# A change to a kernel

A Trainium2 kernel in Tile. Each change is traced through the code before it is run; then its result is given, and at the end why.

## The inputs

From the reference program:

~~~python
D_MODEL = 1024
BATCH = 1
SEQ = 512
DEPTH = 1
DEC_BATCH = 1
DEC_SEQ = 64
PAST_LEN = 256
CHUNK = 64
ML_HEADS = 4
ML_DHEAD = D_MODEL // ML_HEADS
ML_WIDTH = ML_HEADS * ML_DHEAD
CONV_W = 4
ATT_HEADS = 16
ATT_DHEAD = D_MODEL // ATT_HEADS
ATT_WIDTH = ATT_HEADS * ATT_DHEAD
BAND_CHUNKS = 8
MAX_REL = 128
D_FF = ((8 * D_MODEL) // 3 + 127) // 128 * 128
ALPHA = (2.0 * DEPTH) ** 0.25
BETA = (8.0 * DEPTH) ** -0.25
LN_EPS = 1e-5
NEG_INF = -1e30
SEG_SIZES = (ML_WIDTH,) * 4 + (ML_HEADS,) * 2 + (ATT_WIDTH,) * 3 + (D_MODEL,) * 2
SPLIT_IDX = [int(s) for s in np.cumsum(SEG_SIZES)[:-1]]
IN_WIDTH = int(sum(SEG_SIZES))
kernel_name = 'hybrid_streaming_mlstm_bandattn_step'
~~~

The reference program's inputs, by name, type and shape:

~~~text
x_prompt: float32 [1, 512, 1024]
x_sample: float32 [1, 64, 1024]
state_ml_conv: float32 [1, 1, 3, 2048]
state_ml_C: float32 [1, 1, 4, 256, 256]
state_ml_n: float32 [1, 1, 4, 256]
state_ml_m: float32 [1, 1, 4]
cache_att_k: float32 [1, 1, 256, 16, 64]
cache_att_v: float32 [1, 1, 256, 16, 64]
w_in: float32 [1, 1024, 9224]
b_ml_i: float32 [1, 4]
b_ml_f: float32 [1, 4]
ml_conv_w: float32 [1, 4, 2048]
ml_conv_b: float32 [1, 2048]
ml_norm_g: float32 [1, 1024]
att_rel_bias: float32 [1, 16, 257]
w_ml_proj: float32 [1, 1024, 1024]
w_att_proj: float32 [1, 1024, 1024]
w_out: float32 [1, 1024, 1024]
ffn1_w_gu: float32 [1, 1024, 5632]
ffn1_w_down: float32 [1, 2816, 1024]
ffn2_w_gu: float32 [1, 1024, 5632]
ffn2_w_down: float32 [1, 2816, 1024]
ln1_g: float32 [1, 1024]
ln1_b: float32 [1, 1024]
ln2_g: float32 [1, 1024]
ln2_b: float32 [1, 1024]
ln3_g: float32 [1, 1024]
ln3_b: float32 [1, 1024]
~~~

## The kernel

This version passes the check below. Parts that the changes do not touch are left out, as marked.

~~~python
import heapq
from collections import deque
from contextlib import ExitStack
import concourse.bass as bass
import concourse.tile as tile
from concourse import mybir
from concourse.masks import make_identity
from concourse._compat import with_exitstack
F32 = mybir.dt.float32
F32R = mybir.dt.float32r
I32 = mybir.dt.int32
AF = mybir.ActivationFunctionType
ALU = mybir.AluOpType
PSUM = bass.MemoryType.PSUM
P = 128
NP_ = 512
NS = 64
T = NP_ + NS
D = 1024
KT = D // P
FF = 2816
FT = FF // P
HALVES_ = ((0, 256), (256, 320)), ((0, 320), (320, 256))
BLOCK2, BLOCK3 = (0, 128), (0, 128, 192)
BLOCKS_ = (BLOCK2, BLOCK3), (BLOCK3, BLOCK2)
NPAST = 256
ALPHA = 2.0 ** 0.25
EPS = 1e-5
NEG = -1e30
C_LN = 0
# ... lines 31 to 35 left out
class Order:
    def __init__(self):
        self.now = 0.0
        self.heap = []
        self.seq = 0
        self.bg = deque()
        self.bg_t = 0.0
# ... lines 43 to 45 left out
    def pop(self):
        t, _, fn = heapq.heappop(self.heap)
        self.now = max(self.now, t)
        fn()
    def tick(self):
        while self.heap and self.heap[0][0] <= self.now:
            self.pop()
        while self.bg and self.bg_t <= self.now:
            self.bg_t = self.now + self.bg[0][0]
            if next(self.bg[0][1], self) is self:
                self.bg.popleft()
    def force(self, cond):
        while not cond():
            if self.heap:
                self.pop()
            elif next(self.bg[0][1], self) is self:
                self.bg.popleft()
    def drain(self):
        while self.heap:
            self.pop()
@with_exitstack
def tile_layer(ctx: ExitStack, tc: tile.TileContext, ins, outs):
    nc = tc.nc
    PE, ACT, DVE, POOL, SP = nc.tensor, nc.scalar, nc.vector, nc.gpsimd, nc.sync
    ctx.enter_context(tc.manual_schedule(engines={mybir.EngineType.PE}))
    od = Order()
    HALVES, BLOCKS = list(HALVES_[0]), list(BLOCKS_[0])
    later = od.later
    const = ctx.enter_context(tc.tile_pool(name="const", bufs=1))
    wpool = ctx.enter_context(tc.tile_pool(name="wpool", bufs=2))
    slots = ctx.enter_context(tc.tile_pool(name="slots", bufs=24))
    psum = ctx.enter_context(tc.tile_pool(name="psum", bufs=4, space=PSUM))
    uid = [0]
    def hot(off):
        def wrap(fn):
            def run(*a, **k):
                with tc.high_priority(offset=off):
                    return fn(*a, **k)
            return run
        return wrap
    def nm(s):
        uid[0] += 1
        return f"{s}_{uid[0]}"
    def slot(dt, pool=None, tag="s", **kw):
        return (pool or slots).tile([P, T], dt, tag=tag, name=nm(tag), **kw)
    def bank(tag="aux"):
        return psum.tile([P, 512], F32, tag=tag, name=nm(tag))
    def f(ap):
        return ap.bitcast(F32)
# ... lines 95 to 102 stand in the diff
        mm(ps, wh, xh, start, False)
        mm(ps, wh, xl, False, False)
        mm(ps, wl, xh, False, stop)
    def transpose(out, in_, idn):
        PE.transpose(out, in_, idn)
        od.now += 110
    def act(out, in_, func=AF.Copy, **kw):
        ACT.activation(out, in_, func, **kw)
    def tt(out, a, b, op, eng=None):
        return (eng or DVE).tensor_tensor(out, a, b, op=op)
    def stt(out, a, s, b, op0, op1):
        DVE.scalar_tensor_tensor(out=out, in0=a, scalar=s, in1=b, op0=op0, op1=op1)
    def ts(out, a, s1, s2, op0, op1=None, eng=None):
        kw = {} if op1 is None else {"op1": op1}
        (eng or DVE).tensor_scalar(out=out, in0=a, scalar1=s1, scalar2=s2, op0=op0, **kw)
    def pround(out, in_):
        ts(out, in_, 1.0, 0.0, ALU.mult, ALU.add, eng=POOL)
    NWB = 4
# ... lines 121 to 126 stand in the diff
    CPF = (4, 5, 6, 7)
# ... lines 128 to 134 stand in the diff
        while True:
            c = wst["conv"]
            if wst["dma"] < min(len(plan), c + 2):
                i = wst["dma"]
                raws[i] = wpool.tile([P, 1024], F32, tag="wr", name=nm("wr"), bufs=2)
                src = plan[i][1]
# ... lines 141 to 147 stand in the diff
                if plan[c][0] == "if":
                    r3 = raw[:, :n].rearrange("p (k c) -> p k c", c=64)
                    h3 = hi.rearrange("p (k c) -> p k c", c=P)
                    act(h3[:, :, 0:64], r3)
                    tt(h3[:, :, 64:128], r3, f(h3[:, :, 0:64]), ALU.subtract)
                    parts[c] = (hi, None)
                else:
                    lo = wpool.tile([P, 1024], F32R, tag="wl", name=nm("wl"), bufs=NWB)
                    step = n if plan[c][0] not in PIECES else 512
                    for a in range(0, n, step):
                        act(hi[:, a:a + step], raw[:, a:a + step])
                        tt(lo[:, a:a + step], raw[:, a:a + step], f(hi[:, a:a + step]), ALU.subtract,
                           POOL if plan[c][0] in ON_POOL else DVE)
                    parts[c] = (hi, lo)
                wst["conv"] += 1
                continue
            return
    def take(key):
        c = wst["taken"]
        assert plan[c][0] == key, (plan[c][0], key)
        wst["taken"] += 1
        if wst["conv"] <= c:
            pump(1)
        assert c in parts
        later(300, pump)
        return c
    def done(c):
        del parts[c]
        wst["done"] += 1
        later(50, pump)
    NORMAL = (((0,), (0,)), ((0,), (1,)))
# ... lines 179 to 183 left out
    class Act:
        def __init__(self, parts_=None):
            self.p = parts_ or []
            self.ready = None
        def get(self, k, hf):
            if self.ready is not None:
                od.force(lambda: (k, hf) in self.ready)
            return self.p[k]
    def gemm(tiles, xs, cbs, passes=NORMAL, tags=None):
        ids = {}
        pss = {}
        last = {}
        for p, (tl, _) in enumerate(passes):
            for t in tl:
                last[t] = p
        for p, (tl, hl) in enumerate(passes):
            nch = len(tiles[tl[0]])
            k0 = 0
            for c in range(nch):
                for t in tl:
                    if (t, c) not in ids:
                        ids[t, c] = take(tiles[t][c][0])
                nk = tiles[tl[0]][c][1]
                for i in range(nk):
                    k = k0 + i
                    ww = slice(i * P, (i + 1) * P)
                    st, sp = k == 0, c == nch - 1 and i == nk - 1
                    for t in tl:
                        wh, wl = parts[ids[t, c]]
                        for hf in hl:
                            if (t, hf) not in pss:
                                pss[t, hf] = bank(tags[t] if tags else "mm")
                            xh, xl = xs.get(k, hf)
                            o = pss[t, hf][:, :HALVES[hf][1]]
                            mm(o, wh[:, ww], hs(xh, hf), st, False)
                            mm(o, wh[:, ww], hs(xl, hf), False, sp and wl is None)
                            if wl is not None:
                                mm(o, wl[:, ww], hs(xh, hf), False, sp)
                            od.tick()
                for t in tl:
                    if last[t] == p:
                        done(ids[t, c])
                k0 += nk
            for t in tl:
                for hf in hl:
                    cbs[t](hf, pss[t, hf][:, :HALVES[hf][1]])
    def one(key):
# ... lines 231 to 240 stand in the diff
    def plan_in(cols_):
        for c in cols_:
            plan.append((("in", c), w_in[c]))
    plan_ffn(1)
    plan_in((48, 40, 32))
    plan.append(("if", ins["w_if"]))
    for j in range(1, KT):
        plan_in((48 + j, 40 + j, 32 + j))
    plan_in(range(64, 72))
    plan += [(("ap", j), ins["w_ap"][j]) for j in range(KT)]
    for h in range(4):
        plan_in((8 + 2 * h, 9 + 2 * h, 2 * h, 2 * h + 1, 24 + 2 * h, 25 + 2 * h, 16 + 2 * h, 17 + 2 * h))
    plan_in(range(56, 64))
# ... lines 254 to 270 stand in the diff
        load_x(0, k0)
        SP.dma_start(w0[:, 1, ww], ins["w_gu1"][FT, :, ww])
    for k0 in range(0, KT, 2):
        load_x(1, k0)
    cols = const.tile([P, NCOL], F32, name="cols")
    SP.dma_start(cols, ins["cols"])
    one_ = const.tile([P, P], F32, name="one")
    POOL.memset(one_, 1.0)
    ident = const.tile([P, P], F32, name="ident")
    make_identity(nc, ident)
    ones_r = const.tile([P, P], F32R, name="ones_r")
    act(ones_r, one_, scale=1.0 / P)
    mhalf = const.tile([P, 8], F32, name="mhalf")
    POOL.memset(mhalf, -0.5)
    ones_d = const.tile([P, P], F32, name="ones_d")
    POOL.memset(ones_d, 1.0 / D)
    onec = const.tile([P, 1], F32, name="onec")
    POOL.memset(onec, 1.0 / D)
    def ccol(i):
        return cols[:, i:i + 1]
    idle = bank()
    for _ in range(WARM):
# ... lines 293 to 300 stand in the diff
            hi, lo = parts[c]
            act(hi[:, ww], w0[:, c, ww])
            tt(lo[:, ww], w0[:, c, ww], f(hi)[:, ww], ALU.subtract)
            if c < 2:
                split_x(0, k0 + c)
    for k in range(KT):
        split_x(1, k)
    first.close()
    def rsqrt_cols(pool, v, n, tag):
# ... lines 310 to 317 stand in the diff
            self.d = {}
            self.d0 = None
            self.out = Act([None] * KT)
            self.out.ready = set()
            self.prepared = set()
        def cb(self, j):
            return lambda hf, ps: self.collect(j, hf, ps)
        def half(self, j, hf):
            if j not in self.d:
                self.d[j] = slot(F32)
            return hs(self.d[j], hf)
        def residual(self, j, hf):
            dh = self.half(j, hf)
            xh, xl = self.xs.p[j]
            stt(dh, hs(f(xh), hf), self.scale, hs(self.c0, hf), ALU.mult, ALU.subtract)
            stt(dh, hs(f(xl), hf), self.scale, dh, ALU.mult, ALU.add)
            self.prepared.add((j, hf))
        def collect(self, j, hf, ps):
            dh = self.half(j, hf)
            if j == 0:
                xh, xl = self.xs.p[j]
                stt(dh, hs(f(xh), hf), self.scale, ps, ALU.mult, ALU.add)
                stt(dh, hs(f(xl), hf), self.scale, dh, ALU.mult, ALU.add)
                self.prepared.add((j, hf))
                later(2380, lambda: self.shift(hf, dh))
            else:
                od.force(lambda: (j, hf) in self.prepared)
                with tc.high_priority(offset=HOT):
                    tt(dh, ps, dh, ALU.add)
                    self.moments(j, hf, dh)
                if j < KT - 1:
                    self.residual(j + 1, hf)
        def shift(self, hf, dh):
            if self.d0 is None:
                self.d0 = slot(F32R)
            n = HALVES[hf][1]
            cp = bank()
            dr = hs(self.d0, hf)
            act(dr, dh)
            mm(cp[:, :n], ones_r, dr, True, True)
            act(hs(self.c0, hf), cp[:, :n])
            tt(dh, dh, hs(self.c0, hf), ALU.subtract)
            act(hs(self.s1, hf), dh)
            act(hs(self.s2, hf), dh, AF.Square)
            self.residual(1, hf)
        def moments(self, j, hf, dh):
            s1, s2 = hs(self.s1, hf), hs(self.s2, hf)
            sq = self.lp.tile([P, 320], F32, tag="sq", name=nm("sq"), bufs=2)[:, :HALVES[hf][1]]
            act(sq, dh, AF.Square)
            tt(s1, s1, dh, ALU.add)
            tt(s2, s2, sq, ALU.add)
            if j == KT - 1:
                later(L_STATS, lambda: self.stats(hf))
        def sums(self, hf, st, q, s):
            for i, t0 in enumerate(BLOCKS[hf]):
                c = 3 * q + i
                mm(st[:, c:c + 1], s[:, t0:t0 + P], onec, True, True)
        def stats(self, hf):
            lp = self.lp
            s1, s2 = hs(self.s1, hf), hs(self.s2, hf)
            n, nb = HALVES[hf][1], len(BLOCKS[hf])
            st, bc = bank(), bank()[:, :n]
            self.sums(hf, st, 0, s1)
            mm(bc, ones_d, s1, True, True)
            self.sums(hf, st, 1, s2)
            with tc.high_priority(offset=HOT):
                var = lp.tile([P, 3], F32, tag="var", name=nm("var"), bufs=2)[:, :nb]
                m2 = lp.tile([P, 3], F32, tag="m2", name=nm("m2"), bufs=2)[:, :nb]
                act(m2, st[:, 0:nb], AF.Square)
                stt(var, st[:, 3:3 + nb], self.eps, m2, ALU.add, ALU.subtract)
                rs, power = rsqrt_cols(lp, var, nb, f"rs{hf}")
                dg = lp.tile([P, 320], F32, tag="sq", name=nm("dg"), bufs=2)[:, :n]
                tt(dg[:, 0:2 * P].rearrange("p (b c) -> p b c", c=P), ident.unsqueeze(1).to_broadcast([P, 2, P]),
                   rs[:, 0:2].unsqueeze(2).to_broadcast([P, 2, P]), ALU.mult)
                if nb == 3:
                    ts(dg[:, 2 * P:], ident[:, 64:], rs[:, 2:3], None, ALU.mult)
            later(L_MEAN, lambda: self.centre(hf, bc, power))
            later(L_SPREAD, lambda: self.spread(hf, dg))
        def centre(self, hf, bc, power):
            mb = hs(self.c0, hf)
            act(mb, bc)
            with tc.issue_after(power.ins):
                for j in range(KT):
                    dh = hs(self.d[j], hf)
                    tt(dh, dh, mb, ALU.subtract, POOL if j in (CPF if self.final is not None and hf else CP) else DVE)
        def spread(self, hf, dg):
            rb = bank()[:, :HALVES[hf][1]]
            mm(rb, one_, dg, True, True)
            for j in range(KT):
                later(860 * j, lambda j=j: self.apply(j, hf, rb))
        def apply(self, j, hf, rb):
            if (j, 1) not in self.prepared:
                later(300, lambda: self.apply(j, hf, rb))
                return
            t0, n = HALVES[hf]
            dh = hs(self.d[j], hf)
            g = ccol(C_LN + self.gi * 16 + j)
            b_ = ccol(C_LN + self.gi * 16 + 8 + j)
            stt(dh, dh, g, rb, ALU.mult, ALU.mult)
            if self.final is None:
# ... lines 418 to 425 stand in the diff
                SP.dma_start(self.final[:, j, t0:t0 + n], dh)
            else:
                if j % 2 == 0:
                    self.pair = slot(F32)[:, :2 * n].rearrange("p (a c) -> p a c", a=2)
                act(self.pair[:, j % 2, :], dh, AF.Identity, bias=b_)
                if j % 2:
                    SP.dma_start(self.final[:, j - 1:j + 1, t0:t0 + n], self.pair)
        def close(self):
            if self.final is None:
                od.force(lambda: len(self.out.ready) == 2 * KT)
# ... lines 436 to 480 stand in the diff
    mr = gp.tile([64, T + 66], F32R, name="mr")
    sel = gp.tile([64, 4], F32R, name="sel")
    scol = gp.tile([4, 8], F32, name="scol")
    tcol = gp.tile([P, 5, 12], F32, name="tcol")
    tstack = ExitStack()
    tp = tstack.enter_context(tc.tile_pool(name="gtmp", bufs=1, side="right", reuse_waits="tile"))
    rows = tp.tile([P, T], F32, name="rows")
    mw = tp.tile([64, T + 66], F32, name="mw")
    mrow, wd = mw[0:4, 0:T], mw[0:4, T:]
    li, fx, t2, t3 = (tp.tile([4, T], F32, name=s) for s in ("li", "fx", "t2", "t3"))
    t1 = rows[0:4, :]
    z4 = gp.tile([4, 1], F32, name="z4")
    SP.dma_start(scol[:, 0:4], ins["gcol"])
    POOL.memset(z4, 0.0)
    POOL.memset(rows, 0.0)
    POOL.memset(mw, 0.0)
    tt(sel, ident[0:64, 0:4], ident[0:64, 32:36], ALU.add)
    POOL.memset(tcol[:, 4, :], 1.0)
    gdone, behind = [], []
    vf0, kf0, qf0 = (slot(F32, tp, t) for t in ("vf0", "kf0", "qf0"))
    def gate_cb(hf, ps):
        for dst, tmp, p0, bc in ((li, t1, 0, 0), (fx, t2, 32, 1)):
            act(hs(dst, hf), ps[p0:p0 + 4])
            act(hs(tmp, hf), ps[64 + p0:64 + p0 + 4])
            stt(hs(dst, hf), hs(dst, hf), scol[:, bc:bc + 1], hs(tmp, hf), ALU.add, ALU.add)
    def gate_rows():
        with tc.issue_after(behind[-1].ins):
            stt(t1, fx, -1.0, fx, ALU.mult, ALU.max)
        yield None
        yield act(t1, t1, AF.Exp, scale=-1.0)
        yield ts(t2, t1, 2.0, None, ALU.add)
        for a in range(0, T, 144):
            yield DVE.reciprocal(t2[:, a:a + 144], t2[:, a:a + 144])
        yield tt(t1, t1, t2, ALU.mult)
        yield tt(t2, t1, t1, ALU.mult)
        yield ts(t3, t2, 1.0 / 15, None, ALU.mult)
        for c in (13, 11, 9, 7, 5, 3):
            yield stt(t3, t3, 1.0 / c, t2, ALU.add, ALU.mult)
        yield stt(t3, t3, 1.0, t1, ALU.add, ALU.mult)
        yield ts(t3, t3, 2.0, None, ALU.mult)
        yield stt(t3, fx, 0.0, t3, ALU.min, ALU.subtract)
        bcum, arow, mt = t2, t1, t3
        for a, b in ((0, NP_), (NP_, T)):
            yield DVE.tensor_tensor_scan(out=bcum[:, a:b], data0=z4.to_broadcast([4, b - a]), data1=t3[:, a:b], initial=0.0,
                                         op0=ALU.add, op1=ALU.add)
        yield tt(arow, li, bcum, ALU.subtract)
        yield DVE.tensor_tensor_scan(out=mrow[:, :NP_], data0=z4.to_broadcast([4, NP_]), data1=arow[:, :NP_], initial=0.0,
                                     op0=ALU.add, op1=ALU.max)
        yield DVE.tensor_tensor_scan(out=mrow[:, NP_:], data0=z4.to_broadcast([4, NS]), data1=arow[:, NP_:],
                                     initial=scol[:, 2:3], op0=ALU.add, op1=ALU.max)
        yield tt(mt, bcum, mrow, ALU.add)
        SP.dma_start(outs["m"][:, 0:1], mt[:, NP_ - 1:NP_])
        SP.dma_start(outs["m"][:, 1:2], mt[:, T - 1:T])
        for i, (a, b) in enumerate(((0, NP_), (NP_, T))):
            ts(scol[:, 4 + i:5 + i], mrow[:, b - 1:b], -1.0, None, ALU.mult)
            yield act(rows[32:36, a:b], arow[:, a:b], AF.Exp, bias=scol[:, 4 + i:5 + i])
        yield act(rows[64:68, :], mt, AF.Exp, scale=-1.0)
        yield act(wd[:, 0:64], mrow[:, NP_:], AF.Exp, bias=scol[:, 2:3], scale=-1.0)
        yield act(wd[:, 64:65], mrow[:, T - 1:T], AF.Exp, bias=scol[:, 2:3], scale=-1.0)
        yield act(mr, mw)
        yield tt(mr[32:36, :], mw[0:4, :], f(mr[0:4, :]), ALU.subtract)
        for _ in range(6):
            yield None
        for b in range(5):
            w = min(P, T - b * P)
            ps = bank()
# ... lines 547 to 558 left out
    def out_cb(t, key, j):
        def cb(hf, ps):
            act(hs(t, hf), ps)
            if hf == 1:
                SP.dma_start(outs[key][:, j, :], t)
        return cb
    def att_qkv(j):
        ap_ = apool[0]
        st = {}
        def bias():
# ... lines 569 to 585 left out
        def v_tr():
            for b0, nb in ((0, 4), (4, 1)):
# ... lines 588 to 593 left out
                hi = vc[:w, b0:b0 + nb, :, 0:64].rearrange("p b e c -> p (b e) c")
                lo = vc[:w, b0:b0 + nb, :, 64:128].rearrange("p b e c -> p (b e) c")
# ... lines 596 to 637 left out
    def att_core(j, st):
# ... lines 639 to 643 left out
        def softmax(sc, mx, w, then):
# ... lines 645 to 647 left out
            def scale():
# ... lines 649 to 681 left out
        def values(e):
# ... lines 683 to 687 left out
            tmp = ap_.tile([P, 512], F32, tag="sc", name=nm("tmp"), bufs=6)[0:64, :]
# ... lines 689 to 732 left out
    opool.append(ostack.enter_context(tc.tile_pool(name="op", bufs=8, reuse_waits="tile")))
    apool[0] = astack.enter_context(tc.tile_pool(name="att", bufs=1, reuse_waits="tile"))
# ... lines 735 to 740 left out
    for j in range(KT):
# ... lines 742 to 744 left out
        if j == 3:
            od.drain()
            astack.close()
            ospool = tc.tile_pool(name="os", bufs=16, reuse_waits="tile")
# ... lines 749 to 751 left out
            def os_split():
                for o_ in OT:
                    hi, lo = slot(F32R, osp, "os"), slot(F32R, osp, "os")
# ... lines 755 to 772 left out
    hp = hstack.enter_context(tc.tile_pool(name="hp", bufs=8, reuse_waits="tile"))
    HF = []
    mstack = ExitStack()
    mp = mstack.enter_context(tc.tile_pool(name="ml", bufs=1, reuse_waits="tile"))
# ... lines 777 to 790 left out
    def conv_start(ct):
        R = mp.tile([P, LR], F32, tag="R", name=nm("R"))
        def cb(hf, ps):
            if hf == 0:
                POOL.memset(R[:, 0:3], 0.0)
                POOL.tensor_copy(R[:, 515:518], cols[:, C_HIST + 3 * ct:C_HIST + 3 * ct + 3])
                act(R[:, 3:259], ps)
            else:
                act(R[:, 259:515], ps[:, :256])
                act(R[:, 518:582], ps[:, 256:320])
                POOL.tensor_copy(conv_st[:, ct, 0:3], R[:, 512:515])
                POOL.tensor_copy(conv_st[:, ct, 3:6], R[:, 579:582])
        return R, cb
    def conv_rest(R, ct, scale, tail=None):
# ... lines 805 to 811 left out
        hi, lo = slot(F32R, mp, "qk", bufs=8), slot(F32R, mp, "qk", bufs=8)
# ... lines 813 to 830 left out
    def ml_qkov(h, early):
# ... lines 832 to 835 left out
        for e in range(2):
            ct = 8 + 2 * h + e
            R, cb = conv_start(ct)
            gemm(one(("in", ct)), H, [cb])
            kf, hi, lo = conv_rest(R, ct, 1.0 / 16)
            st["k"].append((hi, lo))
            ce = slice(e * P, (e + 1) * P)
            def k_sink(b0, nb, w, v4, ce=ce):
                for b in range(nb):
                    ws = tcol[:w, b0 + b, 4 + h:5 + h]
# ... lines 846 to 849 left out
        for e in range(2):
            ct = 2 * h + e
            R, cb = conv_start(ct)
            gemm(one(("in", ct)), H, [cb])
            _, hi, lo = conv_rest(R, ct, 1.0, qtail[:, e, :])
# ... lines 855 to 923 left out
    def ml_late(h, st):
        W, (ch, cl), (kwh, kwl), wdb, qs_ = st["W"], st["C"], st["kw"], st["wdb"], st["qs"]
        hf_ = mp.tile([P, 5, 258], F32, tag="hf", name=nm("hf"))
        mv = mp.tile([P, 5, 2], F32, tag="mv", name=nm("mv"))
        dn = mp.tile([P, 5, 2], F32, tag="dn", name=nm("dn"))
# ... lines 929 to 959 left out
        def norm():
# ... lines 961 to 969 left out
            rs, _ = rsqrt_cols(mp, var, 5, "mrs")
# ... lines 971 to 976 left out
        def back(e):
# ... lines 978 to 983 left out
            tt(og[:, :NP_], pt, og[:, :NP_], ALU.mult)
            tt(og[:, NP_:], pt2[:, :NS], og[:, NP_:], ALU.mult)
            HF.append(og)
# ... lines 987 to 1001 left out
    mg = Act()
    sg = {}
    pend = []
    for j in range(2):
        gemm(one(("in", 56 + j)), H, [lambda hf, ps, j=j: pend.append((j, hf, ps))])
    od.drain()
    SP.dma_start(outs["conv"], conv_st)
    mstack.close()
    rstack = ExitStack()
    mgp = rstack.enter_context(tc.tile_pool(name="mg", bufs=16, side="right", reuse_waits="tile"))
    hts = ExitStack()
    htp = hts.enter_context(tc.tile_pool(name="ht", bufs=16, side="right", reuse_waits="tile"))
    gmp = hts.enter_context(tc.tile_pool(name="gm", bufs=8, reuse_waits="tile"))
    for j in range(2):
        sg[j] = slot(F32, gmp, "sg")
    for j, hf, ps in pend:
        act(hs(sg[j], hf), ps, AF.Sigmoid)
    HT = Act()
    def ht_split():
        for o in HF:
            hi, lo = slot(F32R, htp, "H"), slot(F32R, htp, "H")
            act(hi, o)
            yield tt(lo, o, f(hi), ALU.subtract)
            HT.p.append((hi, lo))
    od.bg.append((1300, ht_split()))
    for j in range(2, KT):
        s = sg[j] = slot(F32, gmp, "sg")
        gemm(one(("in", 56 + j)), H, [lambda hf, ps, s=s: act(hs(s, hf), ps, AF.Sigmoid)])
    od.force(lambda: len(HT.p) == KT)
    def mp_cb(j):
        def cb(hf, ps):
            s, m = hs(sg[j], hf), hs(matt[j], hf)
            tt(s, s, ps, ALU.mult)
            tt(m, m, s, ALU.add, POOL)
            if len(mg.p) <= j:
                mg.p.append((slot(F32R, mgp, "mg"), slot(F32R, mgp, "mg")))
            hi, lo = mg.p[j]
            act(hs(hi, hf), m)
            tt(hs(lo, hf), m, hs(f(hi), hf), ALU.subtract)
        return cb
    for j in range(KT):
        gemm(one(("mp", j)), HT, [mp_cb(j)])
# ... lines 1044 to 1056 stand in the diff
def kernel(**inputs):
    import numpy as np
    import concourse.bacc as bacc
    from concourse.bass_utils import run_bass_kernel_spmd
    a = {k: np.asarray(v) for k, v in inputs.items()}
    def wtiles(w):
        k, n = w.shape
        return np.ascontiguousarray(w.reshape(k // P, P, n // P, P).transpose(2, 1, 0, 3)).reshape(n // P, P, k)
    def colvec(v):
        return v.reshape(-1, P).T
    x = np.concatenate([a["x_prompt"][0], a["x_sample"][0]], axis=0)
    w_in = a["w_in"][0]
    w_if = np.zeros((P, KT, 64), np.float32)
    w_if[:, :, 0:4] = w_in[:, 4096:4100].reshape(KT, P, 4).transpose(1, 0, 2)
    w_if[:, :, 32:36] = w_in[:, 4100:4104].reshape(KT, P, 4).transpose(1, 0, 2)
    cols = np.zeros((P, NCOL), np.float32)
    for i in range(3):
        cols[:, C_LN + 16 * i:C_LN + 16 * i + 8] = colvec(a[f"ln{i + 1}_g"][0])
        cols[:, C_LN + 16 * i + 8:C_LN + 16 * i + 16] = colvec(a[f"ln{i + 1}_b"][0])
# ... lines 1076 to 1088 left out
    arrays = {
        "xT": np.ascontiguousarray(x.T.reshape(KT, P, T).transpose(1, 0, 2)),
# ... lines 1091 to 1097 left out
        "w_if": w_if.reshape(P, KT * 64),
# ... lines 1099 to 1102 left out
        "kpastT": np.ascontiguousarray(
            a["cache_att_k"][0, 0].reshape(NPAST, D).T.reshape(KT, P, NPAST).transpose(1, 0, 2)),
# ... lines 1105 to 1108 left out
    feed, ins = {}, {}
    for k, v in arrays.items():
        feed[f"in_{k}"] = v
        ins[k] = nc.dram_tensor(f"in_{k}", v.shape, mybir.dt.from_np(v.dtype), kind="ExternalInput").ap()
    outs = {k: nc.dram_tensor(f"out_{k}", s, F32, kind="ExternalOutput").ap() for k, s in _OUTS}
    with tile.TileContext(nc) as tc:
        tile_layer(tc, ins, outs)
    r = run_bass_kernel_spmd(nc, [feed], core_ids=[0]).results[0]
    o = {k: np.asarray(r[f"out_{k}"]) for k, _ in _OUTS}
    def tokens(z):
        return z.transpose(2, 1, 0).reshape(T, D)
    y, kk, vv = tokens(o["y"]), tokens(o["k"]), tokens(o["v"])
    conv = o["conv"].transpose(2, 1, 0).reshape(2, 3, 2 * D)
# ... lines 1122 to 1131 left out
~~~

## The check

Each version is built for the chip and then run in the instruction-level simulator with its race detector on. The run must end, and the outputs must be finite and agree with the reference within bounds. A version can fail by a data race, a semaphore race, a deadlock, NaN or inf, wrong values, a read of memory that it has not written, or a refusal by the build. The simulator fills memory that was never written with NaN and refuses most reads of bytes that still belong to an earlier tile. Tile gives a tile its slot at its first write; tiles of one tag take their slots in the order in which the code first writes them, while other ready work may be reordered; a deadlock over slots is found when the kernel is built. The race detector takes semaphore waits and drains, with what follows from them, as order. Queue order serves between TensorE's matmuls and transposes, except in the row-tile case below; on another engine it does not order a compute instruction's write after an earlier compute instruction's read, whatever the distance. It also counts as data races, when nothing orders them, two engines on one PSUM bank and 32-partition quadrant, reads included; two matmuls from different row tiles of one tiling mode into one bank and quadrant; and two Pool instructions in which different Q7 cores both read or both write the same 16 partitions, the cores being counted from each operand's start partition. A wait on an engine's compute instruction covers its earlier compute instructions. Most reads of SBUF or PSUM bytes last written under another tensor's name are refused, padding included.

## Change 1, to the kernel above

~~~diff
--- before.py
+++ after.py
@@ -95,8 +95,8 @@
     def hs(t, hf):
         t0, n = HALVES[hf]
         return t[:, t0:t0 + n]
-    def mm(out, lhsT, rhs, start, stop):
-        PE.matmul(out, lhsT, rhs, start=start, stop=stop)
+    def mm(out, lhsT, rhs, start, stop, **kw):
+        PE.matmul(out, lhsT, rhs, start=start, stop=stop, **kw)
         n, m = rhs.free_size(), lhsT.free_size()
         od.now += max(n / 2.4, m * 0.83) + 2 if lhsT.dtype == F32R else max(n / 0.6, m * 1.7)
     def mm3(ps, wh, wl, xh, xl, start, stop):
@@ -121,6 +121,8 @@
     HOT = 300
     WARM = 8
     LAST = {1: 6, 2: 6}
+    CL = {1: 2, 2: 3}
+    NX = 10
     PIECES = {("gu2", 0, 0), ("gu2", 0, 1), ("gu2", 1, 0), ("gu2", 1, 1), ("in", 48), ("in", 40), ("in", 32)}
     ON_POOL = {("gu2", 0, 0), ("gu2", 1, 0)}
     CP = (6, 7)
@@ -128,7 +130,7 @@
     GR = 450
     L_MEAN, L_STATS, L_SPREAD = 300, 1440, 4920
     plan = []
-    wst = {"dma": 0, "conv": 0, "taken": 0, "done": 0, "pool": False}
+    wst = {"dma": 0, "conv": 0, "taken": 0, "done": 0, "stop": 0}
     raws, parts = {}, {}
     @hot(30)
     def pump(limit=2):
@@ -141,7 +143,7 @@
                 SP.dma_start(raws[i][:, :src.shape[1]], src)
                 wst["dma"] += 1
                 continue
-            if c < len(plan) and c < wst["taken"] + limit and c < wst["done"] + NWB:
+            if c < wst["stop"] and c < wst["taken"] + limit and c < wst["done"] + NWB:
                 raw = raws.pop(c)
                 n = plan[c][1].shape[1]
                 hi = wpool.tile([P, 1024], F32R, tag="wh", name=nm("wh"), bufs=NWB)
@@ -231,10 +233,12 @@
         return [[(key, KT)]]
     w_in = ins["w_in"]
     DC = ((0, 8), (8, 8), (16, 6))
+    stops = []
     def plan_ffn(n):
-        for j in range(FT):
+        for j in range(CL[n]):
             for e in range(2):
                 plan.append(((f"gu{n}", j, e), ins[f"w_gu{n}"][e * FT + j]))
+        stops.append(len(plan))
         for j in (*range(KT), *range(LAST[n], KT)):
             for c, (k0, nk) in enumerate(DC):
                 plan.append(((f"dn{n}", j, c), ins[f"w_dn{n}"][j][:, k0 * P:(k0 + nk) * P]))
@@ -254,17 +258,20 @@
     plan += [(("mp", j), ins["w_mp"][j]) for j in range(KT)]
     plan += [(("o", j), ins["w_o"][j]) for j in range(KT)]
     plan_ffn(2)
+    stops.append(len(plan))
+    wst["stop"] = stops[0]
     X = Act([(slot(F32R), slot(F32R)) for _ in range(KT)])
     first = ExitStack()
     fpool = first.enter_context(tc.tile_pool(name="first", bufs=1, side="right", reuse_waits="tile"))
     w0 = fpool.tile([P, 3, 1024], F32, name="w0")
-    xr = [fpool.tile([P, KT, n], F32, name=f"xr{hf}") for hf, (_, n) in enumerate(HALVES)]
+    xr = [slot(F32) for _ in range(KT)]
     for c in range(3):
         parts[c] = tuple(wpool.tile([P, 1024], F32R, tag=t, name=nm(t), bufs=NWB) for t in ("wh", "wl"))
     wst["dma"] = wst["conv"] = 3
     def load_x(hf, k0):
         t0, n = HALVES[hf]
-        SP.dma_start(xr[hf][:, k0:k0 + 2, :], ins["xT"][:, k0:k0 + 2, t0:t0 + n])
+        for k in (k0, k0 + 1):
+            SP.dma_start(xr[k][:, t0:t0 + n], ins["xT"][:, k, t0:t0 + n])
     for k0 in range(0, KT, 2):
         ww = slice(k0 * P, (k0 + 2) * P)
         SP.dma_start(w0[:, 0:3:2, ww], ins["w_gu1"][0:2, :, ww].rearrange("c p n -> p c n"))
@@ -293,8 +300,8 @@
         PE.matmul(idle[:, 0:P], one_, one_, start=True, stop=True)
     def split_x(hf, k):
         hi, lo = X.p[k]
-        act(hs(hi, hf), xr[hf][:, k, :])
-        tt(hs(lo, hf), xr[hf][:, k, :], hs(f(hi), hf), ALU.subtract)
+        act(hs(hi, hf), hs(xr[k], hf))
+        tt(hs(lo, hf), hs(xr[k], hf), hs(f(hi), hf), ALU.subtract)
     for k0 in range(0, KT, 2):
         ww = slice(k0 * P, (k0 + 2) * P)
         for c in (0, 1, 2):
@@ -310,8 +317,8 @@
         y = pool.tile([P, n], F32, tag=tag, name=nm(tag))
         return y, POOL.tensor_tensor(y, v, mhalf[:, :n], op=ALU.pow)
     class Norm:
-        def __init__(self, xs, scale, eps, gi, final=None):
-            self.xs, self.scale, self.eps, self.gi, self.final = xs, scale, eps, gi, final
+        def __init__(self, xs, scale, eps, gi, final=None, keep=False):
+            self.xs, self.scale, self.eps, self.gi, self.final, self.keep = xs, scale, eps, gi, final, keep
             self.stack = ExitStack()
             lp = self.lp = self.stack.enter_context(tc.tile_pool(name=nm("ln"), bufs=1, reuse_waits="tile"))
             self.c0, self.s1, self.s2 = slot(F32, lp, "c0"), slot(F32, lp, "s1"), slot(F32, lp, "s2")
@@ -418,8 +425,13 @@
                 if self.out.p[j] is None:
                     self.out.p[j] = (slot(F32R), slot(F32R))
                 hi, lo = self.out.p[j]
-                act(hs(hi, hf), dh, AF.Identity, bias=b_)
-                stt(hs(lo, hf), dh, b_, hs(f(hi), hf), ALU.add, ALU.subtract)
+                if self.keep:
+                    act(dh, dh, AF.Identity, bias=b_)
+                    act(hs(hi, hf), dh)
+                    tt(hs(lo, hf), dh, hs(f(hi), hf), ALU.subtract)
+                else:
+                    act(hs(hi, hf), dh, AF.Identity, bias=b_)
+                    stt(hs(lo, hf), dh, b_, hs(f(hi), hf), ALU.add, ALU.subtract)
                 self.out.ready.add((j, hf))
             elif hf == 0:
                 act(dh, dh, AF.Identity, bias=b_)
@@ -436,45 +448,213 @@
             else:
                 od.drain()
             self.stack.close()
-    def ffn(xs, n, gi, final=None, prev=None):
-        hh = Act()
-        wave = {}
-        with tc.tile_pool(name=nm("ff"), bufs=2 * FT, side="right", reuse_waits="tile") as fp:
-            gts = {}
+    HT_ = T // 2
+    class Combos:
+        def __init__(self, xs, raw, pool):
+            self.xs, self.raw, self.pool, self.n = xs, raw, pool, 0
+            self.b = {}
+        def tile(self):
+            self.n += 1
+            return slot(F32R, self.pool, "tx", bufs=NX) if self.n <= NX else slot(F32R)
+        def make(self, i):
+            k1, k2 = 4 + i, i
+            r1, r2 = self.raw[k1], self.raw[k2]
+            a, b = slice(0, HT_), slice(HT_, T)
+            (h1, l1), (h2, l2) = self.xs.p[k1], self.xs.p[k2]
+            d = self.b[i] = {"b11": (h1[:, a], l1[:, a]), "b21": (h2[:, a], l2[:, a]), "b22": (h2[:, b], l2[:, b])}
+            tmp = self.pool.tile([P, 2, HT_], F32, tag="tt", name=nm("tt"), bufs=1)
+            u, v = tmp[:, 0, :], tmp[:, 1, :]
+            def out(key, src, sign, hi, lo):
+                act(hi, src, scale=sign)
+                if sign > 0:
+                    tt(lo, src, f(hi), ALU.subtract)
+                else:
+                    stt(lo, src, sign, f(hi), ALU.mult, ALU.subtract)
+                d[key] = (hi, lo)
+            ha, la = self.tile(), self.tile()
+            tt(u, r1[:, b], r1[:, a], ALU.subtract)
+            tt(v, r2[:, b], r1[:, b], ALU.subtract)
+            out("t1", u, -1.0, ha[:, a], la[:, a])
+            out("t3", v, 1.0, ha[:, b], la[:, b])
+            hb, lb = self.tile(), self.tile()
+            tt(v, r2[:, b], u, ALU.subtract)
+            out("t2", v, -1.0, hb[:, a], lb[:, a])
+            tt(u, v, r2[:, a], ALU.subtract)
+            out("t4", u, 1.0, hb[:, b], lb[:, b])
+    class Units:
+        def __init__(self, n, j0, hr, pool, combos):
+            self.w, self.hr, self.pool, self.x = ins[f"w_gu{n}"], hr, pool, combos
+            self.raw, self.ws, self.p = {}, {}, {}
+            self.js = list(range(j0, FT))
+        def load(self, j):
+            if j >= FT:
+                return
+            w = self.raw[j] = self.pool.tile([P, 2048], F32, tag="wu", name=nm("wu"), bufs=2)
+            SP.dma_start(w[:, 0:1024], self.w[j])
+            SP.dma_start(w[:, 1024:2048], self.w[FT + j])
+        def parts(self, src, small=False):
+            n = 512 if small else 1024
+            if small:
+                hi, lo = (self.pool.tile([P, 512], F32R, tag=t, name=nm(t), bufs=1) for t in ("ah", "al"))
+            else:
+                hi, lo = (wpool.tile([P, 1024], F32R, tag=t, name=nm(t), bufs=NWB) for t in ("wh", "wl"))
+            act(hi, src)
+            tt(lo, src, f(hi), ALU.subtract)
+            return [(hi[:, a:a + 512], lo[:, a:a + 512]) for a in range(0, n, 512)]
+        @hot(30)
+        def prep(self, j, what):
+            if j >= FT:
+                return
+            w, p = self.raw[j], self.p.setdefault(j, {})
+            if what == "a":
+                p["a12"], p["a11"] = self.parts(w[:, 0:1024])
+            elif what == "s":
+                q = self.pool.tile([P, 2, 512], F32, tag="ws", name=nm("ws"), bufs=1)
+                r = self.pool.tile([P, 2, 512], F32, tag="wt", name=nm("wt"), bufs=1)
+                tt(q, w[:, 512:1536].rearrange("p (a c) -> p a c", c=512),
+                   w[:, 1536:2048].unsqueeze(1).to_broadcast([P, 2, 512]), ALU.add)
+                tt(r[:, 0, :], q[:, 1, :], w[:, 512:1024], ALU.add)
+                tt(r[:, 1, :], r[:, 0, :], w[:, 0:512], ALU.add)
+                self.ws[j] = q, r
+            elif what == "t":
+                p["s2"], p["s4"] = self.parts(self.ws[j][1].rearrange("p a c -> p (a c)"))
+            elif what == "u":
+                p["s3"], p["s1"] = self.parts(self.ws.pop(j)[0].rearrange("p a c -> p (a c)"))
+            else:
+                (p["a22"],) = self.parts(w[:, 1024:1536], True)
+                del self.raw[j]
+        def product(self, ps, j, wk, xk, start, last):
+            wh, wl = self.p[j].pop(wk)
+            for i in range(4):
+                ww = slice(i * P, (i + 1) * P)
+                xh, xl = self.x.b[i][xk]
+                for a, b, lst in ((wh, xh, False), (wh, xl, False), (wl, xh, i == 3)):
+                    mm(ps, a[:, ww], b, start and i == 0 and a is wh and b is xh, lst and last,
+                       skip_group_check=True)
+                od.tick()
+        def copy(self, ps, tag, bufs):
+            e = self.pool.tile([P, HT_], F32, tag=tag, name=nm(tag), bufs=bufs)
+            act(e, ps)
+            return e
+        def run(self, tail):
+            cur = None
+            for j in self.js + [None]:
+                new = None
+                if j is not None:
+                    new = dict(j=j, X=bank("mm")[:, :HT_], h=self.hr.tile([P, T], F32, tag="h", name=nm("h"), bufs=FT + 1))
+                    self.product(new["X"], j, "a11", "b11", True, False)
+                    with tc.high_priority(offset=60):
+                        new["E1"] = self.copy(new["X"], "e1", 1)
+                if cur is not None:
+                    self.finish(cur, j, tail)
+                if j is None:
+                    return
+                h = new["h"]
+                Y = bank("mm")[:, :HT_]
+                self.product(Y, j, "a12", "b21", True, True)
+                with tc.high_priority(offset=60):
+                    tt(h[:, :HT_], Y, new["E1"], ALU.add)
+                    act(h[:, :HT_], h[:, :HT_], AF.Silu)
+                self.prep(j + 1, "a")
+                self.prep(j + 1, "s")
+                self.product(new["X"], j, "s2", "t2", False, False)
+                with tc.high_priority(offset=60):
+                    new["E2"] = self.copy(new["X"], "e2", 2)
+                self.prep(j + 1, "t")
+                Z = new["Z"] = bank("mm")[:, :HT_]
+                self.product(Z, j, "s1", "t1", True, False)
+                self.product(new["X"], j, "s3", "t3", False, False)
+                with tc.high_priority(offset=60):
+                    e3 = self.copy(new["X"], "e3", 1)
+                    c = new["c"] = self.pool.tile([P, HT_], F32, tag="c22", name=nm("c22"), bufs=1)
+                    stt(c, e3, -1.0, Z, ALU.mult, ALU.subtract)
+                self.prep(j + 1, "u")
+                cur = new
+        def finish(self, u, nxt, tail):
+            j, h = u["j"], u["h"]
+            self.product(u["X"], j, "a22", "t4", False, True)
+            with tc.high_priority(offset=60):
+                stt(h[:, :HT_], u["X"], -1.0, h[:, :HT_], ALU.mult, ALU.mult)
+            self.prep(j + 1, "b")
+            self.load(j + 3)
+            if nxt is None:
+                tail()
+            self.product(u["Z"], j, "s4", "b22", False, True)
+            with tc.high_priority(offset=60):
+                tt(h[:, HT_:], u["Z"], u["E2"], ALU.add)
+                act(h[:, HT_:], h[:, HT_:], AF.Silu)
+                tt(h[:, HT_:], h[:, HT_:], u["c"], ALU.mult)
+            self.hr_done(j, h)
+    class Hidden(Act):
+        def __init__(self, raw, pools):
+            super().__init__()
+            self.raw, self.pools = raw, pools
+        def upto(self, k):
+            while len(self.p) <= min(k, FT - 1):
+                j = len(self.p)
+                pool, tag = self.pools[j >= FT // 2]
+                hi, lo = (pool.tile([P, T], F32R, tag=tag, name=nm(tag), bufs=FT + (tag == "h")) for _ in range(2))
+                act(hi, self.raw[j])
+                tt(lo, self.raw[j], f(hi), ALU.subtract)
+                self.p.append((hi, lo))
+        def get(self, k, hf):
+            self.upto(k + 4)
+            return self.p[k]
+    def ffn(xs, n, gi, raw, final=None, prev=None):
+        hh = {}
+        with tc.tile_pool(name=nm("hr"), bufs=FT, side="right", reuse_waits="tile") as hr:
             def gate_cb(j):
                 def cb(hf, ps):
-                    gts[j, hf] = fp.tile([P, 320], F32, tag="gt", name=nm("gt"), bufs=2)[:, :HALVES[hf][1]]
-                    act(gts[j, hf], ps, AF.Silu)
+                    if j not in hh:
+                        hh[j] = hr.tile([P, T], F32, tag="h", name=nm("h"), bufs=FT + 1)
+                    act(hs(hh[j], hf), ps, AF.Silu)
                 return cb
             def up_cb(j):
-                def cb(hf, ps):
-                    gt = gts[j, hf]
-                    if len(hh.p) <= j:
-                        hh.p.append((slot(F32R, fp, "h"), slot(F32R, fp, "h")))
-                    hi, lo = hh.p[j]
-                    tt(gt, gt, ps, ALU.mult)
-                    act(hs(hi, hf), gt)
-                    tt(hs(lo, hf), gt, hs(f(hi), hf), ALU.subtract)
-                return cb
+                return lambda hf, ps: tt(hs(hh[j], hf), hs(hh[j], hf), ps, ALU.mult)
             def key(j, e):
                 return [((f"gu{n}", j, e), KT)]
             if prev is None:
                 gemm([key(0, 0), key(0, 1), key(1, 0)], xs, [gate_cb(0), up_cb(0), gate_cb(1)], WAVE3,
                      ["mm", "mm", "aux"])
-                gemm([key(1, 1)], xs, [up_cb(1)])
             else:
                 gemm([key(0, 0), key(0, 1), key(1, 0), key(1, 1)], xs, [gate_cb(0), up_cb(0), gate_cb(1), up_cb(1)], WAVE4)
                 prev.close()
-            for j in range(2, FT):
-                gemm([key(j, 0)], xs, [gate_cb(j)])
-                gemm([key(j, 1)], xs, [up_cb(j)])
+            with tc.tile_pool(name=nm("sx"), bufs=1, side="right", reuse_waits="tile") as sx:
+                combos = Combos(xs, raw, sx)
+                un = Units(n, CL[n], hr, sx, combos)
+                un.hr_done = hh.__setitem__
+                j0 = CL[n]
+                un.load(j0)
+                un.load(j0 + 1)
+                combos.make(0)
+                un.prep(j0, "a")
+                rest = [(1, 1)] if prev is None else [(2, 0), (2, 1)]
+                for c, (j, e) in enumerate(rest):
+                    gemm([key(j, e)], xs, [up_cb(j) if e else gate_cb(j)])
+                    if c == 0:
+                        combos.make(1)
+                        combos.make(2)
+                        combos.make(3)
+                        un.prep(j0, "s")
+                        un.prep(j0, "t")
+                un.prep(j0, "u")
+                un.prep(j0, "b")
+                un.load(j0 + 2)
+                def tail():
+                    stops.pop(0)
+                    wst["stop"] = stops[0]
+                    pump(2)
+                un.run(tail)
             if final is not None:
                 HALVES[:], BLOCKS[:] = HALVES_[1], BLOCKS_[1]
-            ln = Norm(xs, 2.0 * ALPHA, 4.0 * EPS, gi, final)
-            for j, hl in [(j, (0, 1)) for j in range(LAST[n])] + [(j, (hf,)) for hf in (0, 1) for j in range(LAST[n], KT)]:
-                gemm([[((f"dn{n}", j, c), nk) for c, (_, nk) in enumerate(DC)]], hh, [ln.cb(j)], (((0,), hl),))
+            with tc.tile_pool(name=nm("hc"), bufs=FT, side="right", reuse_waits="tile") as hc:
+                hp_ = Hidden(hh, ((hc, "hc"), (hr, "h")))
+                hp_.upto(5)
+                ln = Norm(xs, 2.0 * ALPHA, 4.0 * EPS, gi, final)
+                for j, hl in [(j, (0, 1)) for j in range(LAST[n])] + [(j, (hf,)) for hf in (0, 1) for j in range(LAST[n], KT)]:
+                    gemm([[((f"dn{n}", j, c), nk) for c, (_, nk) in enumerate(DC)]], hp_, [ln.cb(j)], (((0,), hl),))
         return ln
-    ln1 = ffn(X, 1, 0)
+    ln1 = ffn(X, 1, 0, xr)
     H = ln1.out
     gstack = ExitStack()
     gp = gstack.enter_context(tc.tile_pool(name="gate", bufs=1, side="right", reuse_waits="tile"))
@@ -1044,13 +1224,13 @@
     hts.close()
     hstack.close()
     gate_close = gstack.close
-    ln2 = Norm(H, ALPHA, EPS, 1)
+    ln2 = Norm(H, ALPHA, EPS, 1, keep=True)
     for j in range(5):
         gemm(one(("o", j)), mg, [ln2.cb(j)])
     gemm([[(("o", j), KT)] for j in (5, 6, 7)], mg, [ln2.cb(j) for j in (5, 6, 7)], SKEW3, ["mm", "mm", "aux"])
     rstack.close()
     gate_close()
-    ln3 = ffn(ln2.out, 2, 2, outs["y"], ln2)
+    ln3 = ffn(ln2.out, 2, 2, ln2.d, outs["y"], ln2)
     ln3.close()
 _OUTS = (("y", (P, KT, T)), ("conv", (P, 16, 6)), ("pC", (4, P, 2, 258)), ("sC", (4, P, 2, 258)), ("m", (4, 2)),
          ("k", (P, KT, T)), ("v", (P, KT, T)))
~~~

### Trace

1. The hunks in order.
- `mm` takes extra keywords.
- `CL` and `NX` are added.
- `wst["stop"]` bounds conversion in `pump`.
- `plan_ffn` lists only the first `CL[n]` gate/up pairs and records a stop.
- `xr` becomes eight tiles of tag "s" in `slots`, and `load_x` and `split_x` follow.
- `Norm` gains `keep`, which leaves the biased output in `d`.
- `Combos`, `Units` and `Hidden` are new, and `ffn` is rewritten with pools hr, sx and hc.
- `ln2` is built with `keep=True`, and both `ffn` calls pass raw inputs.

2. Do the seven products give gate and up? With k-tiles 4..7 as row block 1 and 0..3 as block 2, `w[:, 0:512]` is A12, 512:1024 A11, 1024:1536 A22 and 1536:2048 A21.
Prep "s": q0 = A11+A21 (s3), q1 = A22+A21 (s1), r0 = A11+A21+A22 (s2), r1 = r0+A12 (s4). `p["s2"], p["s4"]` and `p["s3"], p["s1"]` unpack in that order.
`make`: u = B12-B11, so t1 = B11-B12; t3 = B22-B12; v = B22-B12+B11, so t2 = -v; t4 = v-B21.

3. Summing bank X:
- After a11·b11, E1 = A11B11, and Y+E1 = A11B11+A12B21 = C11.
- After s2·t2, E2 = A11B11-(A11+A21+A22)(B11-B12+B22).
- After s3·t3 the A11 terms cancel: e3 = -A21B11-A22(B11-B12+B22).
- c = -e3-Z with Z = (A21+A22)(B11-B12) gives A21B12+A22B22 = C22.
- After a22·t4, X = -A21B11-A22B21 = -C21, and `stt(h..., u["X"], -1.0, h...)` restores the sign.
- Z+s4·B22+E2 = A11B12+A12B22 = C12.

The algebra holds, and gate and up meet in the right token halves.

4. PSUM flags. `start and i == 0 and a is wh and b is xh` is true for exactly one matmul per starting product. X starts at a11, Y at a12, Z at s1; s2, s3, a22 and s4 pass False. Could one group's start clear another's bits? The Trainium skill's PSUM page says first_mm clears the whole bank on the written quadrants, but each group has its own `bank("mm")`. The same page allows a synchronised read in mid-group. Tile orders copies E1, E2 and e3 against the next PE write to X, and Z's read for c against s4.
Each vector instruction has at most one PSUM input (Y with E1, e3 with Z, X with h, Z with E2), which that page demands.

5. Bank count. "mm" has 4 buffers: X2, Y2, Z2, X3 for the first pair, then Y3 after `finish` has read X2 and Z2. Z3 and X4 follow on released banks. The PE order a11(j+1), a22(j), s4(j), a12(j+1) never needs a bank whose release comes later in it.

6. `slots`, 24 buffers. X takes 16 and xr 8, so it is full. Do the six extra combos fit? `make` takes 4 tiles per i, 16 in all. i=0 and 1 use 8 of "tx"; i=2 uses two more and then two from `slots`, when xr 0, 4, 1, 5 are free. i=3 wants four: six released less two used leaves four. It fits with none spare, and xr 3 and 7 follow. After the last unit the six combos are released, leaving 8 beside X for `ln1`'s d. `d0` follows release of X[0], once residual 0 has been read.

7. Second `ffn`. `ln2` now keeps 8 d beside 16 outputs, which is 24. `d0` is read last by `shift`, well before `apply`, and H by `residual(7)`. `make(0)` follows `prev.close()`, whose force waits for all 16 entries of `out.ready`, so every half of d has its bias by then. The added `act(hi, dh)` and `tt` follow the in-place write. Tiles in left-out lines that share tag "s" cannot be seen.

8. Weight stream. stops = [4, second, len(plan)]. Entries 0..2 are preset and entry 3 is converted; at c = 4 `c < wst["stop"]` is false. The DMA branch still fetches the two dn pieces into "wr" and returns. `tail` pops once per ffn, so the second stop admits everything up to gu2 j = 2, whose six entries match WAVE4 plus `rest`. For n=1, WAVE3 plus (1,1) makes four. `take` meets its keys in order.

9. "wh"/"wl", 4 buffers. At j0: a, t, u live, then a(j0+1) makes four. t(j0+1) comes after a11 and a12, so a's slot is free. u(j0+1) comes after s1 and s3. Should it have to wait for t(j0), s4 in `finish` releases that and depends on neither u(j0+1) nor its ACT copy. At the last unit, j = 21, `tail` converts two dn pieces while only s4's tile is held. No cycle appears.

10. Raw weights, "wu" of 2: j0 and j0+1 are loaded, j0+2 after prep "b" of j0; `finish(j)` preps "b" of j+1 and loads j+3. Prep "a" of j+1 always finds its raw. At j = 21, `prep(22)` and `load(24)` return. The single buffers ws, wt, ah, al, e1, e3 and c22 are each rewritten after their last reader in program order; e2 has two.

11. `Hidden`. j = 0..10 uses 22 "hc" tiles, matching bufs 22. j = 11..21 needs 22 of the 23 "h" slots. At j = 11, 11 raws are live and 12 slots free; each j takes two and returns one, so j = 21 starts with two free. Taken in ring order, j = 21 lands on slots 19 and 20, whose raws are already split. `hh` has 0..CL-1 from `gate_cb` and the rest from `hr_done`.

12. Space in bytes. hr 23·2304 = 52,992. sx: tx 23,040, tt 2,304, wu 16,384, ws and wt 8,192, ah and al 4,096, e1+e2+e3+c22 5,760, sum 59,776. Together 112,768. The earlier version, with `Norm` open, had 44·2304 + 2·1280 + 3·2304 + 2·1280 = 113,408 before the small tiles, beside the same const, wpool and slots. The new `Norm` stage: 52,992 + 50,688 + 9,472 = 113,152. Both stay below what already fits. Right-side pools close in LIFO order: sx, then hc, then hr.

13. Operands. rhs is 288 columns of F32R and lhsT 128 of F32R, both written as F32R by ACT or DVE. ACT Copy with scale -1 has the form already used for `ones_r`. `skip_group_check` is a builder keyword, on which the Trainium skill does not say. Each half of every combo tile is written before its product, and h is written in both halves before `Hidden` reads it.

14. Weighing. No fault was found. The riskiest new access is the six combo tiles in a full `slots` pool, closed by `make` reading `r1` and `r2` for the last time before the next index asks for room. Lesser risks are the unseen keyword and unseen users of tag "s". The forecast is a pass.

Verdict before the run: it passes the check (chance of passing: 80 in 100).

### Result

The version passed the check. It also gave the right result on a Trainium2 chip.

## Why change 1 passed

A near version deadlocked:

~~~text
DeadlockException: Deadlock detected!
Tile h_514_3253 (needed by I-3255, InstTensorTensor from kernel.py::112) is waiting for a slot of tag 'h' of pool 'hr_32' (bufs=22); all of that tag's slots are held by h_440_2891, h_487_3140, h_488_3141, h_489_3150, h_490_3151, h_494_3166, h_495_3167, h_496_3176, h_497_3177, h_498_3186, h_499_3187, h_500_3196, h_501_3197, h_502_3206, h_503_3207, h_504_3216, h_505_3217, h_506_3226, h_507_3227, h_508_3236, h_509_3237, h_513_3252.
Tile wh_525_3370 (needed by I-3372, InstActivation from kernel.py::110) is waiting for a slot of tag 'wh' of pool 'wpool' (bufs=4); all of that tag's slots are held by wh_473_3074, wh_491_3157, wh_510_3243, wh_517_3295.
[cut]
~~~

From that version to this one:

~~~diff
--- before.py
+++ after.py
@@ -542,5 +542,5 @@
                 new = None
                 if j is not None:
-                    new = dict(j=j, X=bank("mm")[:, :HT_], h=self.hr.tile([P, T], F32, tag="h", name=nm("h"), bufs=FT))
+                    new = dict(j=j, X=bank("mm")[:, :HT_], h=self.hr.tile([P, T], F32, tag="h", name=nm("h"), bufs=FT + 1))
                     self.product(new["X"], j, "a11", "b11", True, False)
                     with tc.high_priority(offset=60):
@@ -567,5 +567,5 @@
                 with tc.high_priority(offset=60):
                     e3 = self.copy(new["X"], "e3", 1)
-                    c = new["c"] = self.pool.tile([P, HT_], F32, tag="c22", name=nm("c22"), bufs=2)
+                    c = new["c"] = self.pool.tile([P, HT_], F32, tag="c22", name=nm("c22"), bufs=1)
                     stt(c, e3, -1.0, Z, ALU.mult, ALU.subtract)
                 self.prep(j + 1, "u")
@@ -594,5 +594,5 @@
                 j = len(self.p)
                 pool, tag = self.pools[j >= FT // 2]
-                hi, lo = (pool.tile([P, T], F32R, tag=tag, name=nm(tag), bufs=FT) for _ in range(2))
+                hi, lo = (pool.tile([P, T], F32R, tag=tag, name=nm(tag), bufs=FT + (tag == "h")) for _ in range(2))
                 act(hi, self.raw[j])
                 tt(lo, self.raw[j], f(hi), ALU.subtract)
@@ -607,5 +607,5 @@
                 def cb(hf, ps):
                     if j not in hh:
-                        hh[j] = hr.tile([P, T], F32, tag="h", name=nm("h"), bufs=FT)
+                        hh[j] = hr.tile([P, T], F32, tag="h", name=nm("h"), bufs=FT + 1)
                     act(hs(hh[j], hf), ps, AF.Silu)
                 return cb
~~~

The tightest place is `Hidden.upto` in its second half. For j = 11..21 it takes `hi` and `lo` from tag "h", which also holds the raw tile being split. Each j takes two slots and gives one back, and the raw tile is released only after the `tt` that writes `lo` has read it.

With `bufs=FT`, 22 slots and 11 live raws leave 11 free at j = 11 and one at j = 21. `hi` takes that one, and `lo` waits for a slot that its own instruction must release.

The message shows this. `h_514_3253` is wanted by an `InstTensorTensor`. The 22 holders are `h_440_2891`, which is likely raw 21, twenty tiles that are likely `hi` and `lo` of j = 11..20, and `h_513_3252`, likely `hi` of 21. The wait for `wh_525_3370` is likely a consequence, since the down products need that `lo`.

`bufs=FT + 1` and `bufs=FT + (tag == "h")` start j = 11 with 12 free and j = 21 with two. The slot count comes from the code, the holders from the message.

The trace in hindsight. The forecast was right, and step 11 decided it: 12 free at j = 11, two at j = 21, both confirmed by recount. Its "Taken in ring order" is a guess about slot choice; the count alone suffices.

Step 6 has one false sentence: "`d0` follows release of X[0]". `shift` writes `d0` before `self.residual(1, hf)` creates `d[1]`, so `d0` is second of nine tiles over eight free slots, and the last d is the one that needs a slot released by then, one of X's or that of `d0` itself, which `shift` has finished with.

Step 14 named the six combo tiles as riskiest; the near version failed in "h" instead. The pass settles the doubts left on `skip_group_check` and on unseen users of tag "s". The byte sums in step 12 recount correctly.

To carry over. When a loop splits tiles in place into two tiles of the same tag, count free slots at the last trip, where the source is still held until the second output is written: that trip needs two free slots.
